# A change to a kernel

A Trainium2 kernel in raw Bass. Each change is traced through the code before it is run; then its result is given, and at the end why.

## The inputs

From the reference program:

~~~python
D_MODEL = 1024
BATCH = 1
SEQ = 512
DEPTH = 1
DEC_BATCH = 8
DEC_SEQ = 4
PAST_LEN = 4096
PAGE_SIZE = 128
HEAD_DIM = 64
NSA_HEADS = 8
NSA_KV_GROUPS = 2
NSA_REP = NSA_HEADS // NSA_KV_GROUPS
NSA_N_BRANCH = 3
CMP_BLOCK = 32
CMP_STRIDE = 16
CMP_SPAN = CMP_BLOCK // CMP_STRIDE
CMP_HIDDEN = 128
SEL_BLOCK = 64
N_SEL = 16
NSA_WINDOW = 512
BLOCKS_PER_PAGE = PAGE_SIZE // SEL_BLOCK
DIL_CONFIGS = ((128, 1), (512, 4), (2048, 16))
N_DIL_GROUPS = 3
DIL_HEADS = 8
SGU_CHUNK = 128
SGU_GROUPS = 8
SGU_WIDTH = SGU_GROUPS * HEAD_DIM
D_FF = 4 * D_MODEL
N_BRANCHES = 3
NSA_Q_W = NSA_HEADS * HEAD_DIM
NSA_KV_W = NSA_KV_GROUPS * HEAD_DIM
DIL_W = DIL_HEADS * HEAD_DIM
COL_SPLITS = (NSA_Q_W, 2 * NSA_N_BRANCH * NSA_KV_W, NSA_N_BRANCH * NSA_HEADS, 3 * N_DIL_GROUPS * DIL_W, 2 * SGU_WIDTH, N_BRANCHES * D_MODEL)
D_IN = sum(COL_SPLITS)
SPLIT_POINTS = tuple(int(c) for c in np.cumsum(COL_SPLITS)[:-1])
BLOCK_Q = 128
SEL_Q_BLOCK = 32
FORCED_SCORE = 1e4
RMS_EPS = 1e-6
~~~

The reference program's inputs, by name, type and shape:

~~~text
x_prompt: float32 [1, 512, 1024]
x_sample: float32 [8, 4, 1024]
cache_cmp_kv: float32 [320, 1, 128, 2, 2, 64]
cache_sel_kv: float32 [320, 1, 128, 2, 2, 64]
cache_win_kv: float32 [8, 1, 512, 2, 2, 64]
cache_dil1_kv: float32 [8, 1, 128, 2, 8, 64]
cache_dil2_kv: float32 [8, 1, 512, 2, 8, 64]
cache_dil3_kv: float32 [8, 1, 2048, 2, 8, 64]
page_table: int32 [8, 32]
norm_mix_g: float32 [1, 1024]
w_in: float32 [1, 1024, 10008]
cmp_pe: float32 [1, 2, 32, 64]
cmp_w1: float32 [1, 2, 2048, 128]
cmp_b1: float32 [1, 2, 128]
cmp_w2: float32 [1, 2, 128, 64]
sgu_ln_g: float32 [1, 512]
sgu_ln_b: float32 [1, 512]
sgu_w: float32 [1, 8, 128, 128]
sgu_b: float32 [1, 8, 128]
w_branch_a: float32 [1, 512, 1024]
w_branch_b: float32 [1, 512, 1024]
w_branch_c: float32 [1, 512, 1024]
w_out: float32 [1, 1024, 1024]
norm_mlp_g: float32 [1, 1024]
w_up: float32 [1, 1024, 4096]
w_down: float32 [1, 4096, 1024]
norm_final_g: float32 [1024]
~~~

## The kernel

This version passes the check below. Parts that the changes do not touch are left out, as marked.

~~~python
from contextlib import ExitStack
import numpy as np
import concourse.bass as bass
from concourse import mybir
F32 = mybir.dt.float32
I32 = mybir.dt.int32
ALU = mybir.AluOpType
ACT = mybir.ActivationFunctionType
AX = mybir.AxisListType
P = 128
D = 1024
KD = D // P
SEQ = 512
B = 8
S = 4
NS = B * S
NT = SEQ + NS
HT = NT // 2
# ... lines 19 to 22 left out
DH = 64
G = 2
R = 4
SCALE = DH ** -0.5
# ... lines 27 to 37 left out
GELU_C = 0.7978845608028654
GELU_A = 0.044715
RMS_EPS = 1e-6
LN_EPS = 1e-5
RING = 9
UNIT = KD * P
# ... lines 44 to 47 left out
C_EPS = C_ONE + P
# ... lines 49 to 67 left out
def shape_constants():
# ... lines 69 to 73 left out
    for at, d in ((C_MC, 1), (C_M4, 4), (C_M16, 16)):
# ... lines 75 to 85 left out
    at = np.arange(P)
# ... lines 87 to 108 left out
    r[:, R_SGU:R_SGU + NS] = (b[:, None] == (np.arange(NS) // S)[None, :]) & (
        s[:, None] <= (np.arange(NS) % S)[None, :])
    return c, r
U_V = 0
U_U = U_V + 4
# ... lines 114 to 120 stand in the diff
def weight_stream(w_in, w_a, w_b, w_c, w_out, w_up, w_down):
    w = np.zeros((N_UNITS, P, UNIT), np.float32)
    def cols(m, c):
        return m[:, c].reshape(-1, P, len(c)).transpose(1, 0, 2)
    def unit(u, m, c):
        w[u].reshape(P, KD, P)[:, :, :len(c)] = cols(m, c)
# ... lines 127 to 132 left out
    at = 1304 + 4608
# ... lines 134 to 136 left out
    for i in range(4):
        w[U_V + i] = v[:, 2 * i:2 * i + 2].reshape(P, UNIT)
    for p in range(4):
        for n in range(9):
            unit(U_DIL + 9 * p + n, w_in, 1304 + n * 512 + P * p + np.arange(P))
# ... lines 142 to 157 stand in the diff
        unit(U_UP + j, w_up, P * j + np.arange(P))
    for j in range(8):
        m = cols(w_down, P * j + np.arange(P))
# ... lines 161 to 184 left out
class Chain:
    def __init__(self, eng, sem):
        self.eng, self.sem, self.n, self.base, self.per = eng, sem, 0, 0, 0
    def on(self, eng):
        self.eng = eng
        return self
    def link(self, ins):
        self.n += 1
        ins.then_inc(self.sem, 1)
        self.wait()
    def count(self, ins):
        self.n += 1
        ins.then_inc(self.sem, 1)
    def wait(self):
        at = self.base + self.n
        hold(self.eng, self.sem, at)
    def enter(self, turn, per):
        self.start, self.per, self.base = self.n, per, turn * per
# ... lines 203 to 206 left out
        self.base = 0
MET = [None, 32]
def hold(eng, sem, value):
    if not isinstance(value, int):
        eng.wait_ge(*MET)
    eng.wait_ge(sem, value)
def trunk(nc, t):
    ctx = ExitStack()
    with ctx:
        def sb(name, shape, stack=ctx, dt=F32):
            return stack.enter_context(nc.sbuf_tensor(name, shape, dt))
        def sem(name):
            return ctx.enter_context(nc.semaphore(name))
        banks = [ctx.enter_context(nc.psum_tensor(f"bank{i}", [P, 512], F32)) for i in range(8)]
# ... lines 221 to 223 left out
        hT = sb("hT", [P, KD, NT])
        oaT = sb("oaT", [P, R, NT])
        obT = sb("obT", [P, 4, NT])
        ocT = sb("ocT", [P, 4, NT])
# ... lines 228 to 230 left out
        bgate = sb("bgate", [P, 2, 3])
        ident = con[:, C_ID:C_ID + P]
        ones = con[:, C_ONE:C_ONE + P]
# ... lines 234 to 240 stand in the diff
        def ring_slot(wr, u):
            return wr[:, u % RING, :]
        class Track:
            put = 0
        bulk = [("dil3", b) for b in range(B)] + [("dil2", b) for b in range(B)] \
            + [("dil1", b) for b in range(B)] + [("win", b) for b in range(B)]
        sent = {"n": 0}
        def bulk_copies(eng, n):
            for name, b in bulk[sent["n"]:sent["n"] + n]:
                src, dst = t["cache_" + name], t["new_" + name]
                w, c = src.shape[1], src.shape[2]
                n_el = (w - S) * c
                if sent["n"] and sent["n"] % 2 == 0:
                    eng.wait_ge(sm["bulk_done"], 16 * sent["n"])
# ... lines 255 to 262 left out
        def load_units(sp, wr, u0, n):
            for u in range(u0, u0 + n):
                if u >= RING:
                    sp.wait_ge(sm["w_used"], u - RING + 1)
                sp.dma_start(ring_slot(wr, u), t["w"][u]).then_inc(w_landed[u % RING], 16)
        def unit_landed(eng, u, turn=0, per=0):
# ... lines 269 to 280 left out
        xk = sb("xk", [P, KD * NT], pc)
        xT = xk[:, :].rearrange("p (k q) -> p k q", k=KD)
# ... lines 283 to 286 left out
        p1 = ExitStack()
# ... lines 288 to 339 left out
        def rms_act(act, ch, src, sqb, n, rstd, squares=True):
# ... lines 341 to 798 left out
        def att_dve(dve, ch, turn, base, widths, nsa, masks, gate=None):
# ... lines 800 to 871 left out
        s_xa = sem("chunk_joined")
# ... lines 873 to 1185 left out
        s_dr = sem("dil_tile_copied")
# ... lines 1187 to 1303 left out
        for gg in range(2):
# ... lines 1305 to 1308 left out
        for gg in range(2):
# ... lines 1310 to 1317 left out
        p4 = ExitStack()
# ... lines 1319 to 1325 left out
        imp = sb("imp", [P, NSEG + 1], p4)
        score = [sb(f"score{i}", [P, NB], p4) for i in range(2)]
        part = sb("part", [P, NB], p4)
        best = sb("best", [P, 8], p4)
# ... lines 1330 to 1335 stand in the diff
        LQ = GB * 3 * 136
        lq = [w1f[:, LQ * i:LQ * i + LQ].rearrange("p (j g c) -> p j g c", j=GB, g=3)
# ... lines 1338 to 1343 stand in the diff
        s_w = sem("window_scores_ready")
        s_wr = sem("window_scores_read")
        s_s = sem("sel_scores_ready")
        s_sr = sem("sel_scores_read")
        s_a = sem("cmp_scores_ready")
# ... lines 1349 to 1352 left out
        s_imr = sem("importance_read")
# ... lines 1354 to 1368 left out
        s_dp = sem("dil_probs_ready")
        s_dt = sem("dil_probsT_written")
        s_dc = sem("dil_probsT_read")
# ... lines 1372 to 1375 left out
        def quad_landed(eng, n):
            for who in range(2):
                got = sum(quad_shares(m)[who] for m in range(n % NQ, n + 1, NQ))
                if quad_shares(n)[who]:
                    eng.wait_ge(s_ql[n % NQ][who], 16 * got)
        def quad_read(eng, n):
            name, gg, c = QUADS[n]
            if name == "win_k":
                eng.wait_ge(s_w, gg + 1)
            elif name == "sel":
                eng.wait_ge(s_s, 8 * gg + c + 1)
            elif name == "sel_v":
                eng.wait_ge(s_e, 10 * gg + c + 1)
# ... lines 1389 to 1394 left out
        def load_quad(eng, engine, who, n):
# ... lines 1396 to 1413 left out
            if name == "win_k":
                src = t["win_k"][b].rearrange("j p n -> p j n")
            elif name == "win_v":
                src = t["win_v"][b].rearrange("j p c n -> p j (c n)")
            elif name == "dil_v":
                src = t["dil_v"][b, :, c, :].rearrange("j p n -> p j n")
            elif c == 0:
                src = t["dil_k0"][b].rearrange("j p n -> p j n")
            else:
                src = t["dil_k12"][b, (c - 1) // 2, (c - 1) % 2].rearrange("j p n -> p j n")
# ... lines 1424 to 1518 left out
        def sel_act(act, gg, c):
            act.wait_ge(s_s, 8 * gg + c + 1)
            act.activation(T[gg][:, 512 * c:512 * c + 512], banks[4 + c % 2][:, :],
                           ACT.Copy).then_inc(s_sr, 1)
# ... lines 1523 to 1543 left out
        def sel_exp_act(act, gg):
            act.wait_ge(s_sm, gg + 1)
            act.activation(T[gg][:, 0:T_NEW + S], T[gg][:, 0:T_NEW + S], ACT.Exp, scale=SCALE,
                           bias=mt[:, gg, 1:2], accum_out=dn[:, gg, 1:2])
            act.activation(T[gg][:, T_NEW + S:T_CMP], T[gg][:, T_NEW + S:T_CMP], ACT.Exp, scale=SCALE,
                           bias=mt[:, gg, 2:3], accum_out=dn[:, gg, 2:3]).then_inc(s_se, 1)
# ... lines 1550 to 1572 left out
        def dil_exp_act(act, gg):
            act.wait_ge(s_dm, gg + 1)
            act.activation(TD[gg][:, :], TD[gg][:, :], ACT.Exp, scale=SCALE, bias=md[:, gg:gg + 1],
                           accum_out=dd[:, gg:gg + 1]).then_inc(s_de, 1)
        def dil_probs_dve(dve, ch, gg):
            dve.wait_ge(s_de, gg + 1)
            ch.link(dve.reciprocal(dd[:, gg:gg + 1], dd[:, gg:gg + 1]))
            dve.tensor_scalar(TD[gg][:, :], TD[gg][:, :], dd[:, gg:gg + 1], None,
                              ALU.mult).then_inc(s_dp, 1)
# ... lines 1582 to 1587 left out
        def flip_pe(pe, gg, k):
            at = 10 * gg + k
            if k in (0, 8, 9):
                pe.wait_ge(s_sp, 3 * gg + (1, 2, 3)[(0, 8, 9).index(k)])
# ... lines 1592 to 1598 stand in the diff
                last = pe.transpose(banks[4 + at % 3][0:m, P * i:P * i + P], T[gg][:, c0:c0 + m], ident)
            last.then_inc(s_ft, 1)
        def flip_act(act, gg, k):
            at = 10 * gg + k
            act.wait_ge(s_ft, at + 1)
            if at >= 3:
                act.wait_ge(s_e, at - 2)
            bank, to = banks[4 + at % 3], pT[:, at % 3, :]
            if k < 9:
                act.activation(to, bank[:, :], ACT.Copy).then_inc(s_fc, 1)
                return
            for i, (c0, m) in enumerate(turns_of(k)):
                last = act.activation(to[0:m, P * i:P * i + P], bank[0:m, P * i:P * i + P], ACT.Copy)
            last.then_inc(s_fc, 1)
# ... lines 1613 to 1641 left out
        def spread_pe(pe, gg):
            pe.wait_ge(s_om, gg + 1)
            pe.wait_ge(s_dc, gg + 1)
            pe.matmul(banks[1][:, 0:64], om[:, :], row[:, R_SPR:R_SPR + 64], start=True,
                      stop=True).then_inc(s_os, 1)
        def spread_act(act, gg):
            act.wait_ge(s_os, gg + 1)
            act.activation(oaT[:, :, SEQ + 16 * gg:SEQ + 16 * gg + 16],
                           banks[1][:, 0:64].rearrange("p (r t) -> p r t", r=R),
                           ACT.Copy).then_inc(s_or, 1)
        def dil_flip_pe(pe, gg):
            pe.wait_ge(s_dp, gg + 1)
            pe.wait_ge(s_dsr, 2)
# ... lines 1655 to 1660 stand in the diff
                                    TD[gg][:, P * c:P * c + m], ident)
            last.then_inc(s_dt, 1)
        def dil_flip_act(act, gg):
            act.wait_ge(s_dt, gg + 1)
            if gg:
                act.wait_ge(s_dvv, 10 * gg)
            for n in range(2):
                act.activation(pTD[:, 512 * n:512 * n + 512], banks[n][:, :], ACT.Copy)
            act.activation(pTD[:, 1024:1152], banks[2][:, 0:P], ACT.Copy)
            act.activation(pTD[0:12, 1152:1280], banks[2][0:12, P:2 * P], ACT.Copy).then_inc(s_dc, 1)
        def dil_values_pe(pe, gg, c):
            if c == 0:
                pe.wait_ge(s_dc, gg + 1)
# ... lines 1674 to 1693 left out
        def dil_spread_pe(pe, gg):
            pe.wait_ge(s_dom, gg + 1)
            pe.wait_ge(s_dc, gg + 1)
# ... lines 1697 to 1699 left out
            last.then_inc(s_dos, 1)
        def dil_spread_act(act, gg):
            act.wait_ge(s_dos, gg + 1)
# ... lines 1703 to 1708 stand in the diff
            def _(sp):
                def load_new(gg):
                    for g in range(3):
# ... lines 1712 to 1726 left out
            @block.gpsimd
            def _(pool):
                for n in range(len(QUADS)):
# ... lines 1730 to 1761 stand in the diff
                ch.count(dve.memset(imp[:, :], 0.0))
                ch.link(dve.memset(qb[:, :, :], 0.0))
                for g in range(G):
# ... lines 1765 to 1801 left out
            def _(pe):
                pe.wait_ge(s_qb, 1)
                cmp_pe(pe)
# ... lines 1805 to 1813 stand in the diff
                    flip_pe(pe, gg, 0)
                    flip_pe(pe, gg, 1)
                    if gg:
                        spread_pe(pe, 0)
                        dil_spread_pe(pe, 0)
                    dil_flip_pe(pe, gg)
# ... lines 1820 to 1827 stand in the diff
        pc.close()
        FACTORS = {1: ("A11", "B11"), 2: ("A12", "B21"), 3: ("S4", "B22"), 4: ("A22", "T4"),
                   5: ("S1", "T1"), 6: ("S2", "T2"), 7: ("S3", "T3")}
        ORDER = (1, 2, 6, 7, 4, 5, 3)
        SEVEN = {2: 1, 6: 2, 7: 3, 4: 4, 5: 6, 3: 7}
        ELEVEN = {2: 2, 6: 3, 7: 4, 4: 8, 5: 10, 3: 11}
        p6 = ExitStack()
        x6 = sb("x6", [P, KD, NT], p6)
        wr7 = sb("wring7", [P, 6, UNIT], p6)
        ws = sb("wsum", [P, 2, 3, 512], p6)
        u7 = sb("u7", [P, 5, HT], p6)
        th = sb("th", [P, 3, 4 * HT], p6)
        acc = sb("acc", [P, NT], p6)
        sqt = sb("sqt", [P, 2, NT], p6)
# ... lines 1842 to 1877 stand in the diff
            if units == 2:
# ... lines 1879 to 1900 stand in the diff
             "T4": cols_of(tm[:, 2, :], 4)}
        def input_sum(dve, b, n):
            out, x, y = {"T1": ("T1", "T3", "B11"), "T2": ("T2", "B22", "T1"),
                         "T3": ("T3", "B22", "T3"), "T4": ("T4", "B21", "T2")}[n]
            return dve.tensor_tensor(b[out], b[x], b[y], ALU.subtract)
        def weight_sum(dve, w, n):
            out, x, y, op = (("S1", "S3", "A22", ALU.add), ("S2", "S1", "A11", ALU.subtract),
                             ("S3", "A11", "S3", ALU.subtract), ("S4", "A12", "S2", ALU.subtract))[n]
            return dve.tensor_tensor(w[out], w[x], w[y], op)
        def product(pe, bank, w, b, k_tiles, first, last):
            for k in range(k_tiles):
                mm = pe.matmul(bank, w[:, P * k:P * k + P], b[:, k, :], start=first and k == 0,
                               stop=last and k == k_tiles - 1)
            return mm
        def made6(eng, at, n):
            if n == 3:
                eng.wait_ge(s_bu, at + 1)
            else:
                eng.wait_ge(s_bm, 6 * at + ORDER.index(n) + 1)
        def sum_of_squares_pe(pe, hf, bank, added, ready, done):
            c = slice(HT * hf, HT * hf + HT)
            pe.wait_ge(*added)
            pe.wait_ge(*ready)
            for m, q in enumerate((acc[:, c], sqt[:, 0, c], sqt[:, 1, c])):
                mm = pe.matmul(bank, ones, q, start=m == 0, stop=m == 2)
            mm.then_inc(done, 1)
        def residual_dve(dve, x, p, p1, scale, s_done, base, made, kept, s_last):
            u2, u3 = u7[:, 0, :], u7[:, 1, :]
            def add(out, a):
                if scale == 1.0:
                    ins = dve.tensor_tensor(out, a, out, ALU.add)
                else:
                    ins = dve.scalar_tensor_tensor(out=out, in0=a, scalar=scale, in1=out,
                                                   op0=ALU.mult, op1=ALU.add)
                ins.then_inc(s_done, 1)
            def read(n):
                dve.wait_ge(s_done, base + n)
# ... lines 1938 to 1949 left out
            dve.tensor_tensor(u2, p[6], p1, ALU.add).then_inc(s_done, 1)
            made(7)
            read(3)
            dve.tensor_tensor(u3, p[7], u2, ALU.add).then_inc(s_done, 1)
# ... lines 1954 to 1977 left out
        def squares_act(act, jp, st):
            for k in (2 * jp, 2 * jp + 1):
                if k >= 3:
                    act.wait_ge(s_xa, 5 * st + k - 2)
                act.activation(acc[:, :] if k == 0 else sqt[:, k % 2, :], x6[:, k, :],
                               ACT.Square).then_inc(s_xs, 1)
        def squares_dve(dve, jp, st):
            for k in (2 * jp, 2 * jp + 1):
                dve.wait_ge(s_xs, 6 * st + k + 1)
                if k:
                    if k > 1:
                        dve.wait_ge(s_xa, 5 * st + k - 1)
                    dve.tensor_tensor(acc[:, :], acc[:, :], sqt[:, k % 2, :], ALU.add
                                      ).then_inc(s_xa, 1)
        def tiles_of_x(jp):
            return [[x6[:, 2 * jp + a, HT * b:HT * b + HT] for b in range(2)] for a in range(2)]
# ... lines 1994 to 2158 stand in the diff
        s_rd = sem("up_product_read")
        s_at = sem("activation_tile_ready")
        flat_h = hT[:, :, :].rearrange("p k q -> p (k q)")
# ... lines 2162 to 2169 left out
        TB = {}
        for g in range(4):
            for name in ("B11", "T3", "B21", "B22"):
                TB[g, name] = cols_of(homes.pop(0), 4)
        for g in range(3):
            for name in ("T1", "T2", "T4"):
# ... lines 2176 to 2182 stand in the diff
            return {"A11": a11, "A12": a12, "S3": a21, "A22": a22, "S1": s[:, 0, :], "S2": s[:, 1, :],
                    "S4": s[:, 2, :]}
        def pair_landed(eng, v):
            for x in range(U7 + 2 * v, U7 + 2 * v + 2):
# ... lines 2187 to 2202 left out
        with nc.Block() as block:
            @block.sync
            def _(sp):
# ... lines 2206 to 2209 left out
                for hf in range(2):
                    for m in range(2 if hf == 0 else 4):
                        n = 4 if hf == 0 else 2
                        sp.wait_ge(sm["h_ready"], 3 * KD + KD * hf + n * m + n)
# ... lines 2214 to 2217 left out
            def _(act):
                def root(n, hf, bank):
                    act.wait_ge(sm["ss_ready"], 2 * n + hf)
                    act.activation(rstd[:, HT * hf:HT * hf + HT], bank[:, 0:HT], ACT.Sqrt,
                                   scale=1.0 / D, bias=con[:, C_EPS:C_EPS + 1]
# ... lines 2223 to 2225 left out
                for n, at in enumerate(FIRST):
                    act.wait_ge(s_pr, n + 1) if n < 3 else act.wait_ge(s_u7, 1)
                    act.activation(u7[:, at, :], first_bank(at), ACT.Relu).then_inc(s_ar, 1)
# ... lines 2229 to 2244 left out
            def _(dve):
# ... lines 2246 to 2268 left out
                def tile_sums(i):
                    b = {n: TB[i // 4, n][:, i % 4, :]
                         for n in ("B11", "T3", "B21", "B22", "T1", "T2", "T4")}
                    for n in ("T1", "T2", "T3", "T4"):
                        ins = input_sum(dve, b, n)
# ... lines 2274 to 2339 left out
                for jp in range(4):
# ... lines 2341 to 2347 left out
                    def made(n):
                        if n == 3:
                            dve.wait_ge(s_u7, 16 + 4 * jp + 4)
                        else:
                            dve.wait_ge(s_dp, DP + 6 * jp + ORDER.index(n) + 1)
# ... lines 2353 to 2358 left out
            def _(pe):
                pair_landed(pe, 0)
                for hf in range(2):
                    for k in range(KD):
                        pe.wait_ge(sm["h_ready"], KD + KD * hf + k + 1)
                        for u in range(2):
                            mm = pe.matmul(first_bank(2 * u + hf), wr7[:, (U7 + u) % 6, P * k:P * k + P],
# ... lines 2366 to 2369 left out
                for i in range(1, 16):
                    w = weight_tiles(i)
                    pair_landed(pe, i)
                    for o, n in enumerate(ORDER):
# ... lines 2374 to 2382 left out
                        if n in (6, 7, 3):
                            pe.wait_ge(s_wt, WT + 4 * (i - 1) + {6: 2, 7: 3, 3: 4}[n])
# ... lines 2385 to 2389 left out
                for jp in range(4):
                    for g in range(4):
# ... lines 2392 to 2394 left out
                        for o, n in enumerate(ORDER):
                            if g == 0:
                                if o == 1:
                                    pe.wait_ge(s_ar, kept(15 + jp))
                                elif o == 0 and jp < 2:
                                    pe.wait_ge(s_rd, up_read(14 + jp, 7))
                                elif o == 0:
                                    pe.wait_ge(s_dr, DR + 11 * (jp - 2) + 11)
                                elif jp == 0:
                                    pe.wait_ge(s_rd, up_read(15, SEVEN[ORDER[o - 1]]))
                                else:
                                    pe.wait_ge(s_dr, DR + 11 * (jp - 1) + ELEVEN[ORDER[o - 1]])
                            if jp == 0 and o == 0:
                                pe.wait_ge(s_at, at_sums(4 * g + 3))
                            if n in (6, 7, 3):
                                pe.wait_ge(s_wt, WT + 4 * (v - 1) + {6: 2, 7: 3, 3: 4}[n])
                            a, b = FACTORS[n]
                            mm = product(pe, prod_bank7(16 + jp, n), w[a], TB[g, b], 4, g == 0,
                                         g == 3)
                            if o == 6:
                                mm.then_inc(s_u7, 1)
                            elif g == 3:
                                mm.then_inc(s_dp, 1)
                            if v == 31 and n in (5, 3):
                                hf = 0 if n == 5 else 1
# ... lines 2420 to 2426 left out
                sp.wait_ge(sm["out_done"], 48 + 16 * 6)
                sp.wait_ge(sm["store_done"], 256)
                sp.wait_ge(sm["bulk_done"], 16 * sent["n"])
# ... lines 2430 to 2436 stand in the diff
       ("w1", (P, 2, 16, HID)), ("w2", (HID, 2, DH)), ("pe_t", (P, 2, 16)), ("b1", (HID, 2)),
       ("page_table", (1, B * PAGES)), ("cmp_pages", (320, P, 256)), ("sel_pages", (320, P, 256)),
       ("win_k", (B, P, 512)), ("win_v", (B, P, 4, P)), ("dil_k0", (B, P, 512)),
       ("dil_k12", (B, 4, 2, P, 512)), ("dil_v", (B, P, 9, 512)),
# ... lines 2441 to 2443 left out
def kernel(x_prompt, x_sample, cache_cmp_kv, cache_sel_kv, cache_win_kv, cache_dil1_kv,
# ... lines 2445 to 2452 left out
    a = {
# ... lines 2454 to 2462 left out
        "bs": np.concatenate([f(sgu_b)[0], np.tile(f(sgu_b)[0, :, :S], (1, B))], 1
# ... lines 2464 to 2479 left out
    for name, shape in _IN:
# ... lines 2481 to 2483 left out
        t[name] = nc.dram_tensor(f"in_{name}", shape, mybir.dt.from_np(v.dtype),
                                 kind="ExternalInput").ap()
# ... lines 2486 to 2508 left out
~~~

## The check

Each version is built for the chip and then run in the instruction-level simulator with its race detector on. The run must end, and the outputs must be finite and agree with the reference within bounds. A version can fail by a data race, a semaphore race, a deadlock, NaN or inf, wrong values, a read of memory that it has not written, or a refusal by the build. The simulator fills memory that was never written with NaN and refuses most reads of bytes that still belong to an earlier tile.

## Change 1, to the kernel above

~~~diff
--- before.py
+++ after.py
@@ -114,7 +114,8 @@
 U_A = U_U + 4
 U_DIL = U_A + 11
 U_MIX = U_DIL + 36
-U_OUT = U_MIX + 36
+U_BR = U_MIX + 24
+U_OUT = U_BR + 12
 U_UP = U_OUT + 8
 U_DN = U_UP + 32
 N_UNITS = U_DN + 32
@@ -142,16 +143,11 @@
     at = 1304 + 4608 + 1024
     rows = np.concatenate([g * 256 + r * DH + d for r in range(R) for g in range(G)])
     br = [w_a[rows], w_b, w_c]
-    u = U_MIX
-    for f in range(13):
-        if f < 12:
-            for h in range(2):
-                unit(u + h, w_in, at + f % 3 * D + P * (2 * (f // 3) + h) + np.arange(P))
-            u += 2
-        if f:
-            w[u] = np.concatenate([cols(br[(f - 1) % 3], P * (2 * ((f - 1) // 3) + h) + np.arange(P))
-                                   for h in range(2)], 1).reshape(P, UNIT)
-            u += 1
+    for f in range(12):
+        two = [P * (2 * (f // 3) + h) + np.arange(P) for h in range(2)]
+        for h in range(2):
+            unit(U_MIX + 2 * f + h, w_in, at + f % 3 * D + two[h])
+        w[U_BR + f] = np.concatenate([cols(br[f % 3], c) for c in two], 1).reshape(P, UNIT)
     for j in range(8):
         w[U_OUT + j] = cols(w_out, P * j + np.arange(P))[:, [0, 2, 4, 6, 1, 3, 5, 7]].reshape(P, UNIT)
     for j in range(32):
@@ -234,7 +230,7 @@
         names = ("const_landed g_landed sq_ready ss_ready std_ready h_ready w_used "
                  "dve_chain act_chain bulk_done out_done store_done".split())
         sm = {n: sem(n) for n in names}
-        x_landed = [sem(f"x_landed{k}") for k in range(KD)]
+        x_landed = [sem(f"input_landed{k}") for k in range(KD)]
         w_landed = [sem(f"w_landed{i}") for i in range(RING)]
         MET[0] = sm["const_landed"]
         dve_chain = Chain(None, sm["dve_chain"])
@@ -1330,6 +1326,7 @@
         mt = sb("mt", [P, 2, 3], p4)
         dn = sb("dn", [P, 2, 3], p4)
         md = sb("md", [P, 2], p4)
+        gst = sb("gst", [P, 2, NT], p4)
         dd = sb("dd", [P, 2], p4)
         om = sb("om", [P, P], p4)
         w1f = w1[:, :, :, :].rearrange("p k j h -> p (k j h)")
@@ -1338,6 +1335,11 @@
               for i in range(2)]
         omD = w1f[:, 2 * LQ:2 * LQ + 512]
         dvn = con[0:3 * S, C_HEAD:C_HEAD + GB * 512].rearrange("p (j n) -> p j n", j=GB)
+        gw = [xk[:, UNIT * i:UNIT * i + UNIT] for i in range(2)]
+        s_gw = [x_landed[4], x_landed[5]]
+        s_gh = sem("gate_half_ready")
+        s_gr = sem("gate_half_read")
+        s_gs = [x_landed[6], x_landed[7]]
         s_ql = [[sem(f"quad_landed{i}"), sem(f"quad_landed_pool{i}")] for i in range(NQ)]
         s_vn = sem("new_values_landed")
         s_qb = sem("queries_ready")
@@ -1592,7 +1594,7 @@
             if at >= 3:
                 pe.wait_ge(s_fc, at - 2)
             elif at == 2:
-                pe.wait_ge(s_imr, 2)
+                pe.wait_ge(s_gr, GATES_K)
             else:
                 pe.wait_ge(s_sr, 16)
             for i, (c0, m) in enumerate(turns_of(k)):
@@ -1655,6 +1657,7 @@
             if gg:
                 pe.wait_ge(s_or, gg)
                 pe.wait_ge(s_dor, gg)
+                pe.wait_ge(s_gr, BEFORE_V[9])
             for c in range(10):
                 m = P if c < 9 else 12
                 last = pe.transpose(banks[c // 4][0:m, P * (c % 4):P * (c % 4) + P],
@@ -1703,6 +1706,52 @@
             act.activation(obT[:, :, SEQ + 16 * gg:SEQ + 16 * gg + 16],
                            banks[2][:, 0:64].rearrange("p (k t) -> p k t", k=4),
                            ACT.Copy).then_inc(s_dor, 1)
+        GATES_K, GATES_V = 24, 24
+        BEFORE_K = [GATES_K * i // 17 for i in range(18)]
+        BEFORE_V = [GATES_K + GATES_V * i // 18 for i in range(19)]
+        def gate_halves(gg, c, keys):
+            if keys:
+                at = c - 1 if gg == 0 else 8 + c
+                n = list(range(BEFORE_K[at], BEFORE_K[at + 1])) if at >= 0 else []
+            else:
+                n = list(range(BEFORE_V[9 * gg + c], BEFORE_V[9 * gg + c + 1])) if c < 9 else []
+            return n[:-1], n[-1:]
+        def gate_bank(h):
+            return banks[6 if h < GATES_K else 0][:, 0:HT]
+        def gate_load(act, u):
+            if u < 2:
+                act.wait_ge(s_a, 1)
+            else:
+                act.wait_ge(s_gh, 2 * u - 2)
+            act.dma_start(gw[u % 2], t["w"][U_MIX + u]).then_inc(s_gw[u % 2], 16)
+        def gate_pe(pe, halves):
+            for h in halves:
+                u, hf = h // 2, h % 2
+                if hf == 0:
+                    pe.wait_ge(s_gw[u % 2], 16 + 16 * (u // 2 + 1))
+                if h == 0:
+                    pe.wait_ge(s_imr, 2)
+                elif h == GATES_K:
+                    pe.wait_ge(s_dc, 1)
+                else:
+                    pe.wait_ge(s_gr, h)
+                for k in range(KD):
+                    mm = pe.matmul(gate_bank(h), gw[u % 2][:, P * k:P * k + P],
+                                   hT[:, k, HT * hf:HT * hf + HT], start=(k == 0), stop=(k == KD - 1))
+                mm.then_inc(s_gh, 1)
+        def gate_act(act, halves):
+            for h in halves:
+                u, hf = h // 2, h % 2
+                if hf == 0 and u >= 2:
+                    act.wait_ge(s_gs[u % 2], 16 + 16 * (u // 2))
+                act.wait_ge(s_gh, h + 1)
+                act.activation(gst[:, u % 2, HT * hf:HT * hf + HT], gate_bank(h), ACT.Tanh, scale=0.5
+                               ).then_inc(s_gr, 1)
+                if hf:
+                    if u + 2 < 24:
+                        gate_load(act, u + 2)
+                    act.wait_ge(s_gr, h + 1)
+                    act.dma_start(t["scr_gates"][u], gst[:, u % 2, :]).then_inc(s_gs[u % 2], 16)
         with nc.Block() as block:
             SECOND = QAT["sel_v", 1, 0]
             @block.sync
@@ -1730,32 +1779,38 @@
                     load_quad(pool, mybir.EngineType.Pool, 1, n)
             @block.scalar
             def _(act):
+                gate_load(act, 0)
+                gate_load(act, 1)
                 cmp_exp_act(act)
-                for c in range(8):
-                    sel_act(act, 0, c)
-                sel_exp_act(act, 0)
-                sel_act(act, 1, 0)
-                dil_exp_act(act, 0)
-                for c in range(1, 8):
-                    sel_act(act, 1, c)
-                for k in range(2):
-                    flip_act(act, 0, k)
-                dil_flip_act(act, 0)
-                for k in range(2, 10):
-                    flip_act(act, 0, k)
-                    if k == 3:
-                        sel_exp_act(act, 1)
-                    if k == 4:
-                        dil_exp_act(act, 1)
-                for k in range(2):
-                    flip_act(act, 1, k)
-                spread_act(act, 0)
-                dil_spread_act(act, 0)
-                dil_flip_act(act, 1)
-                for k in range(2, 10):
-                    flip_act(act, 1, k)
+                for gg in range(2):
+                    for c in range(9):
+                        mid, end = gate_halves(gg, c, True)
+                        gate_act(act, mid)
+                        if c < 8:
+                            sel_act(act, gg, c)
+                        gate_act(act, end)
+                        if gg and c == 4:
+                            sel_exp_act(act, 0)
+                            dil_exp_act(act, 0)
+                for gg in range(2):
+                    for k in range(2):
+                        flip_act(act, gg, k)
+                    if gg:
+                        spread_act(act, 0)
+                        dil_spread_act(act, 0)
+                    dil_flip_act(act, gg)
+                    for c in range(10):
+                        if c < 8:
+                            flip_act(act, gg, c + 2)
+                        mid, end = gate_halves(gg, c, False)
+                        gate_act(act, mid + end)
+                        if gg == 0 and c == 4:
+                            sel_exp_act(act, 1)
+                            dil_exp_act(act, 1)
                 spread_act(act, 1)
                 dil_spread_act(act, 1)
+                for i in range(2):
+                    act.wait_ge(s_gs[i], 16 + 16 * 12)
             @block.vector
             def _(dve):
                 ch = dve_chain.on(dve)
@@ -1805,9 +1860,12 @@
                 for gg in range(2):
                     window_pe(pe, gg)
                     for c in range(9):
+                        mid, end = gate_halves(gg, c, True)
                         dil_step_pe(pe, gg, c)
+                        gate_pe(pe, mid)
                         if c < 8:
                             sel_pe(pe, gg, c)
+                        gate_pe(pe, end)
                         if gg == 0 and c == 0:
                             importance_pe(pe)
                 for gg in range(2):
@@ -1820,8 +1878,10 @@
                     for c in range(10):
                         if c < 8:
                             flip_pe(pe, gg, c + 2)
+                        mid, end = gate_halves(gg, c, False)
                         values_pe(pe, gg, c)
                         dil_values_pe(pe, gg, c)
+                        gate_pe(pe, mid + end)
                 spread_pe(pe, 1)
                 dil_spread_pe(pe, 1)
         p4.close()
@@ -1842,36 +1902,26 @@
         pA = ExitStack()
         mT = sb("mT", [P, KD, NT], pA)
         tm = sb("tm", [P, 3, 4 * HT], pA)
-        tb = sb("tb", [P, 3, 3, 2 * HT], pA)
-        gm = sb("gm", [P, 2, 4, HT], pA)
+        GM = 4
+        gm = sb("gm", [P, GM, 2, NT], pA)
         s_x6 = sem("x_again_landed")
         s_bu = sem("merge_pair_used")
         s_bm = sem("merge_product_ready")
         s_bk = sem("merge_first_product_kept")
         s_bs = sem("merge_product_read")
         s_wm = sem("merge_weight_sums_ready")
-        s_tm = sem("merge_input_sums_ready")
-        s_gt = sem("merge_gates_ready")
+        s_gl = [x_landed[i] for i in range(GM)]
+        s_bt = sem("branch_tile_ready")
+        s_br = sem("branch_tile_read")
         s_mt = sem("merged_ready")
         s_xs = sem("x_square_ready")
         s_xa = sem("x_square_added")
         s_xl6 = sem("last_square_ready")
-        SEQ6 = []
-        for f in range(13):
-            SEQ6 += [("g", f)] if f < 12 else []
-            SEQ6 += [("b", f - 1)] if f else []
-        SEQ6 += [("o", f) for f in range(4)]
-        UNIT6 = [0]
-        for kind, f in SEQ6:
-            UNIT6 += [UNIT6[-1] + (1 if kind == "b" else 2)]
-        BASE6 = [0]
-        for kind, f in SEQ6:
-            BASE6 += [BASE6[-1] + (11 if kind == "o" else 7)]
         def stream_landed(eng, x):
             s = x % 6
-            eng.wait_ge(w_landed[s], 16 * (-(-(U_MIX - s) // RING) + x // 6 + 1))
+            eng.wait_ge(w_landed[s], 16 * (-(-U_MIX // RING) - (s >= 1) + x // 6 + 1))
         def load_stream(sp, x):
-            sp.dma_start(wr7[:, x % 6, :], t["w"][U_MIX + x]).then_inc(w_landed[x % 6], 16)
+            sp.dma_start(wr7[:, x % 6, :], t["w"][U_BR + x]).then_inc(w_landed[x % 6], 16)
         def prod_bank(at, n):
             return banks[(ORDER.index(n) - at) % 8][:, 0:HT]
         def parts(x, units, m):
@@ -1879,22 +1929,15 @@
                 a, b = wr7[:, x % 6, :], wr7[:, (x + 1) % 6, :]
                 return a[:, 0:512], a[:, 512:1024], b[:, 0:512], b[:, 512:1024]
             return tuple(wr7[:, x % 6, 256 * i:256 * i + 256] for i in range(4))
-        def weights6(at):
-            kind, f = SEQ6[at]
-            a11, a12, a21, a22 = parts(UNIT6[at], 1 if kind == "b" else 2, at)
-            n = 256 if kind == "b" else 512
-            s = [ws[:, at % 2, i, 0:n] for i in range(3)]
+        def weights6(f):
+            a11, a12, a21, a22 = parts(12 + 2 * f, 2, f)
+            s = [ws[:, f % 2, i, :] for i in range(3)]
             return {"A11": a11, "A12": a12, "S3": a21, "A22": a22, "S1": s[0], "S2": s[1], "S4": s[2]}
         def cols_of(ap, k):
             return ap.rearrange("p (k q) -> p k q", k=k)
         H = {"B11": hT[:, 0:4, 0:HT], "T3": hT[:, 0:4, HT:NT], "B21": hT[:, 4:8, 0:HT],
              "B22": hT[:, 4:8, HT:NT], "T1": cols_of(th[:, 0, :], 4), "T2": cols_of(th[:, 1, :], 4),
              "T4": cols_of(th[:, 2, :], 4)}
-        BR = []
-        for i, src in enumerate((oaT, obT, ocT)):
-            BR += [{"B11": src[:, 0:2, 0:HT], "T3": src[:, 0:2, HT:NT], "B21": src[:, 2:4, 0:HT],
-                    "B22": src[:, 2:4, HT:NT], "T1": cols_of(tb[:, i, 0, :], 2),
-                    "T2": cols_of(tb[:, i, 1, :], 2), "T4": cols_of(tb[:, i, 2, :], 2)}]
         mP = mT[:, :, :].rearrange("p (j two) q -> p j two q", two=2)
         M = {"B11": mP[:, :, 0, 0:HT], "T3": mP[:, :, 0, HT:NT], "B21": mP[:, :, 1, 0:HT],
              "B22": mP[:, :, 1, HT:NT], "T1": cols_of(tm[:, 0, :], 4), "T2": cols_of(tm[:, 1, :], 4),
@@ -1994,165 +2037,137 @@
         with nc.Block() as block:
             @block.sync
             def _(sp):
-                for x in range(6):
+                def load_gates(f):
+                    for h in range(2):
+                        sp.dma_start(gm[:, f % GM, h, :], t["scr_gates"][2 * f + h]
+                                     ).then_inc(s_gl[f % GM], 16)
+                for x in range(3):
                     load_stream(sp, x)
-                for k in range(KD):
-                    sp.dma_start(x6[:, k, :], t["xT"][:, k, :]).then_inc(s_x6, 16)
-                for x in range(6, 50):
-                    sp.wait_ge(s_bu, max(at for at in range(28) if UNIT6[at] <= x - 6) + 1)
+                for f in range(2):
+                    load_gates(f)
+                for x in range(3, 6):
                     load_stream(sp, x)
+                for f in range(2, GM):
+                    load_gates(f)
+                for x in range(6, 26):
+                    sp.wait_ge(s_bu, x - 5 if x < 18 else 12 + (x - 18) // 2 + 1)
+                    load_stream(sp, x)
+                    if x < 14:
+                        sp.wait_ge(s_br, 4 * (x - 5) + 1)
+                        load_gates(x - 2)
+                    if x < 14 and x >= 6 + 0:
+                        sp.dma_start(x6[:, x - 6, :], t["xT"][:, x - 6, :]).then_inc(s_x6, 16)
             @block.scalar
             def _(act):
-                for at, (kind, f) in enumerate(SEQ6):
-                    made6(act, at, 1)
-                    if at:
-                        act.wait_ge(s_bs, BASE6[at - 1] + (3 if SEQ6[at - 1][0] == "o" else 2))
-                    act.activation(u7[:, 4, :], prod_bank(at, 1), ACT.Copy).then_inc(s_bk, 1)
-                    if kind == "g":
-                        for q, n in ((0, 1), (2, 4), (3, 5), (1, 7)):
-                            act.wait_ge(s_bs, BASE6[at] + n)
-                            g = gm[:, f % 2, q, :]
-                            act.activation(g, g, ACT.Tanh, scale=0.5).then_inc(s_gt, 1)
-                    elif kind == "o" and f < 3:
-                        act.wait_ge(s_bs, BASE6[at] + 11)
+                for f in range(4):
+                    act.wait_ge(s_bm, 6 * f + 1)
+                    if f:
+                        act.wait_ge(s_bs, 11 * (f - 1) + 3)
+                    act.activation(u7[:, 4, :], prod_bank(f, 1), ACT.Copy).then_inc(s_bk, 1)
+                    if f < 3:
+                        act.wait_ge(s_bs, 11 * f + 11)
                         squares_act(act, f, 0)
             @block.vector
             def _(dve):
                 ch = dve_chain.on(dve)
-                def weight_sum6(at, n):
-                    if at >= 24 + 4:
-                        return
-                    w = weights6(at)
+                def weight_sum6(f, n):
                     if n == 0:
-                        for x in range(UNIT6[at], UNIT6[at + 1]):
+                        for x in range(12 + 2 * f, 14 + 2 * f):
                             stream_landed(dve, x)
-                        if at >= 2:
-                            dve.wait_ge(s_bu, at - 1)
+                        if f >= 2:
+                            dve.wait_ge(s_bu, 12 + f - 1)
                     elif n in (1, 3):
-                        dve.wait_ge(s_wm, 4 * at + (n + 1) // 2)
-                    weight_sum(dve, w, n).then_inc(s_wm, 1)
-                def input_sums(b, at, names=("T1", "T2", "T3", "T4")):
-                    for n in names:
-                        if n in ("T2", "T4"):
-                            dve.wait_ge(s_tm, at + {"T2": 1, "T4": 2}[n])
-                        input_sum(dve, b, n).then_inc(s_tm, 1)
-                input_sums(H, 0, ("T1", "T2"))
-                weight_sum6(0, 0)
-                weight_sum6(0, 1)
-                input_sums(H, 0, ("T3",))
-                weight_sum6(0, 2)
-                input_sums(H, 0, ("T4",))
-                weight_sum6(0, 3)
-                for at, (kind, f) in enumerate(SEQ6):
-                    base = BASE6[at]
-                    p = {n: prod_bank(at, n) for n in ORDER}
-                    u2, u3, c1, c2, p1 = (u7[:, n, :] for n in range(5))
-                    if kind == "o":
-                        for n in range(4):
-                            weight_sum6(at + 1, n)
-                        if f == 0:
-                            dve.wait_ge(s_x6, 16 * KD)
-                        else:
-                            squares_dve(dve, f - 1, 0)
-                        residual_dve(dve, tiles_of_x(f), p, p1, 0.5, s_bs, base,
-                                     lambda n: made6(dve, at, n), (s_bk, at + 1),
-                                     s_xl6 if f == 3 else None)
-                        continue
+                        dve.wait_ge(s_wm, 4 * f + (n + 1) // 2)
+                    weight_sum(dve, weights6(f), n).then_inc(s_wm, 1)
+                for f in range(12):
                     jp, i = f // 3, f % 3
-                    m = [[mT[:, 2 * jp + a, HT * b:HT * b + HT] for b in range(2)] for a in range(2)]
-                    g = [gm[:, f % 2, q, :] for q in range(4)]
-                    def to(q, c):
-                        return g[q] if kind == "g" else c
-                    def gated(q, c, n):
-                        if kind == "g":
-                            return
-                        dve.wait_ge(s_gt, 4 * f + {0: 1, 2: 2, 3: 3, 1: 4}[q])
-                        dve.wait_ge(s_bs, base + n)
-                        out = m[q // 2][q % 2]
-                        ins = dve.scalar_tensor_tensor(out=out if i == 0 else c, in0=g[q], scalar=1.0,
-                                                       in1=c, op0=ALU.add, op1=ALU.mult)
-                        if i == 0:
-                            ch.count(ins)
-                            return
-                        ch.link(ins)
-                        ins = dve.tensor_tensor(out, out, c, ALU.add)
-                        if i == 2:
-                            ins.then_inc(s_mt, 1)
-                        else:
-                            ch.count(ins)
-                    dve.wait_ge(s_bk, at + 1)
-                    made6(dve, at, 2)
-                    dve.tensor_tensor(to(0, c1), p[2], p1, ALU.add).then_inc(s_bs, 1)
-                    weight_sum6(at + 1, 0)
-                    gated(0, c1, 1)
-                    made6(dve, at, 6)
-                    dve.tensor_tensor(u2, p[6], p1, ALU.add).then_inc(s_bs, 1)
-                    weight_sum6(at + 1, 1)
-                    made6(dve, at, 7)
-                    dve.wait_ge(s_bs, base + 2)
-                    dve.tensor_tensor(u3, p[7], u2, ALU.add).then_inc(s_bs, 1)
-                    weight_sum6(at + 1, 2)
-                    made6(dve, at, 4)
-                    dve.wait_ge(s_bs, base + 3)
-                    dve.tensor_tensor(to(2, c2), p[4], u3, ALU.add).then_inc(s_bs, 1)
-                    weight_sum6(at + 1, 3)
-                    gated(2, c2, 4)
-                    made6(dve, at, 5)
-                    dve.tensor_tensor(to(3, c1), p[5], u3, ALU.add).then_inc(s_bs, 1)
-                    dve.tensor_tensor(u2, p[5], u2, ALU.add).then_inc(s_bs, 1)
-                    gated(3, c1, 5)
-                    made6(dve, at, 3)
-                    dve.wait_ge(s_bs, base + 6)
-                    dve.tensor_tensor(to(1, c2), p[3], u2, ALU.add).then_inc(s_bs, 1)
-                    gated(1, c2, 7)
-                    if at < 2:
-                        for n in range(2 * at, min(2 * at + 2, 3)):
-                            input_sums(BR[n], 4 + 4 * n)
-                    if kind == "b" and i == 2:
+                    dve.wait_ge(s_gl[f % GM], 16 + 32 * (f // GM + 1))
+                    for q, (h, b) in enumerate(((0, 0), (1, 0), (0, 1), (1, 1))):
+                        dve.wait_ge(s_bt, 3 * f + q + 1) if q < 3 else dve.wait_ge(s_bu, f + 1)
+                        c = slice(HT * b, HT * b + HT)
+                        g, m = gm[:, f % GM, h, c], mT[:, 2 * jp + h, c]
+                        dve.scalar_tensor_tensor(
+                            out=m if i == 0 else g, in0=g, scalar=1.0,
+                            in1=banks[4 * (f % 2) + q][:, 0:HT], op0=ALU.add,
+                            op1=ALU.mult).then_inc(s_br, 1)
+                        if i:
+                            dve.wait_ge(s_br, 4 * f + q + 1)
+                            ins = dve.tensor_tensor(m, m, g, ALU.add)
+                            if i == 2:
+                                ins.then_inc(s_mt, 1)
+                            else:
+                                ch.count(ins)
+                    if i == 1:
+                        ch.wait()
+                    if i == 2:
                         b = {n: M[n][:, jp, :] for n in M}
-                        for n, name in enumerate(("T1", "T2", "T3", "T4")):
+                        for name in ("T1", "T2", "T3", "T4"):
                             if name != "T3":
                                 dve.wait_ge(s_mt, 8 * jp + {"T1": 4, "T2": 5, "T4": 6}[name])
                             input_sum(dve, b, name).then_inc(s_mt, 1)
+                    if f == 10:
+                        for n in range(4):
+                            weight_sum6(0, n)
+                for f in range(4):
+                    if f < 3:
+                        for n in range(4):
+                            weight_sum6(f + 1, n)
+                    if f == 0:
+                        dve.wait_ge(s_x6, 16 * KD)
+                    else:
+                        squares_dve(dve, f - 1, 0)
+                    def made(n):
+                        if n == 3:
+                            dve.wait_ge(s_bu, 12 + f + 1)
+                        else:
+                            dve.wait_ge(s_bm, 6 * f + ORDER.index(n) + 1)
+                    residual_dve(dve, tiles_of_x(f), {n: prod_bank(f, n) for n in ORDER}, u7[:, 4, :],
+                                 0.5, s_bs, 11 * f, made, (s_bk, f + 1), s_xl6 if f == 3 else None)
             @block.tensor
             def _(pe):
-                for at, (kind, f) in enumerate(SEQ6):
-                    w = weights6(at)
-                    for x in range(UNIT6[at], UNIT6[at + 1]):
+                for f in range(12):
+                    stream_landed(pe, f)
+                    src = (oaT, obT, ocT)[f % 3]
+                    for q, (h, b) in enumerate(((0, 0), (1, 0), (0, 1), (1, 1))):
+                        if f >= 2:
+                            pe.wait_ge(s_br, 4 * (f - 2) + q + 1)
+                        for k in range(4):
+                            mm = pe.matmul(banks[4 * (f % 2) + q][:, 0:HT],
+                                           wr7[:, f % 6, 512 * h + P * k:512 * h + P * k + P],
+                                           src[:, k, HT * b:HT * b + HT], start=(k == 0), stop=(k == 3))
+                        mm.then_inc(s_bt if q < 3 else s_bu, 1)
+                for f in range(4):
+                    w = weights6(f)
+                    for x in range(12 + 2 * f, 14 + 2 * f):
                         stream_landed(pe, x)
                     for o, n in enumerate(ORDER):
-                        if o == 0 and at > 1:
-                            pe.wait_ge(s_bs, BASE6[at - 1])
-                        elif o == 1 and at:
-                            pe.wait_ge(s_bk, at)
-                        elif o > 1 and at:
-                            last = ELEVEN if SEQ6[at - 1][0] == "o" else SEVEN
-                            pe.wait_ge(s_bs, BASE6[at - 1] + last[ORDER[o - 1]])
+                        if f == 0:
+                            if n in (1, 2, 6, 7, 4):
+                                pe.wait_ge(s_mt, 24 + {1: 1, 2: 2, 6: 6, 7: 7, 4: 8}[n])
+                        elif o == 0 and f > 1:
+                            pe.wait_ge(s_bs, 11 * (f - 1))
+                        elif o == 1:
+                            pe.wait_ge(s_bk, f)
+                        elif o > 1:
+                            pe.wait_ge(s_bs, 11 * (f - 1) + ELEVEN[ORDER[o - 1]])
                         if n in (6, 7, 3):
-                            pe.wait_ge(s_wm, 4 * at + {6: 2, 7: 3, 3: 4}[n])
-                        if at == 0 and n in (6, 7, 4):
-                            pe.wait_ge(s_tm, {6: 2, 7: 3, 4: 4}[n])
-                        elif kind == "b" and f < 3 and n == 6:
-                            pe.wait_ge(s_tm, 4 + 4 * f + 4)
-                        elif kind == "o" and f == 0 and n in (1, 2, 6, 7, 4):
-                            pe.wait_ge(s_mt, 24 + {1: 1, 2: 2, 6: 6, 7: 7, 4: 8}[n])
+                            pe.wait_ge(s_wm, 4 * f + {6: 2, 7: 3, 3: 4}[n])
                         a, b = FACTORS[n]
-                        rhs = H if kind == "g" else BR[f % 3] if kind == "b" else M
-                        product(pe, prod_bank(at, n), w[a], rhs[b], 2 if kind == "b" else 4, True, True
+                        product(pe, prod_bank(f, n), w[a], M[b], 4, True, True
                                 ).then_inc(s_bu if n == 3 else s_bm, 1)
-                        if at == 27 and n in (5, 3):
+                        if f == 3 and n in (5, 3):
                             hf = 0 if n == 5 else 1
-                            sum_of_squares_pe(pe, hf, banks[5 if hf else 4][:, 0:HT], (s_xa, 5),
+                            sum_of_squares_pe(pe, hf, banks[4 + hf][:, 0:HT], (s_xa, 5),
                                               (s_xl6, hf + 1), sm["ss_ready"])
         pA.close()
         p7 = ExitStack()
         QT = 4 * HT
         a7 = sb("aT", [P, 14, QT], p7)
         rstd = th[:, 0, 0:NT]
-        s_dp, DP = s_bm, 6 * 28
-        s_dr, DR = s_bs, BASE6[28]
-        s_wt, WT = s_wm, 4 * 28
-        s_ar, AR = s_bk, 28
+        s_dp, DP = s_bm, 24
+        s_dr, DR = s_bs, 44
+        s_wt, WT = s_wm, 16
+        s_ar, AR = s_bk, 4
         s_u7 = sem("ffn_pair_used")
         s_th = sem("hidden_sums_ready")
         s_pr = sem("up_product_ready")
@@ -2176,7 +2191,7 @@
                 TB[g, name] = cols_of(homes.pop(0), 4)
         for name in ("T1", "T2", "T4"):
             TB[3, name] = cols_of(late.pop(0), 4)
-        U7 = U_UP - U_MIX
+        U7 = U_UP - U_BR
         def weight_tiles(v):
             a11, a12, a21, a22 = parts(U7 + 2 * v, 2, v)
             s = ws[:, v % 2, :, :]
@@ -2430,7 +2445,7 @@
 _OUTS = [("yT", (P, KD, NT)), ("kvT", (P, 6, SEQ)), ("kvS", (P, 6, NS)), ("dilT", (4, P, 6, SEQ)),
          ("new_win", (B, 512, 256)), ("new_dil1", (B, 128, 1024)), ("new_dil2", (B, 512, 1024)),
          ("new_dil3", (B, 2048, 1024)), ("sgu_v", (NS, 512))]
-_SCRATCH = [("scr_gate", (B, G, S, R, 3)), ("scr_v", (NS, 2, P))]
+_SCRATCH = [("scr_gates", (24, P, NT)), ("scr_gate", (B, G, S, R, 3)), ("scr_v", (NS, 2, P))]
 _IN = [("xT", (P, KD, NT)), ("con", (P, C_END)), ("row", (P, R_END)), ("norm_g", (P, 3, KD)),
        ("w", (N_UNITS, P, UNIT)), ("ln_g", (1, 512)), ("ln_b", (1, 512)), ("wsT", (P, 8, P)),
        ("ws4", (NS, 8, NS)), ("bs", (2, 4, P + NS)), ("half", (2, P)),
~~~

### Trace

1. Hunks in order.
 - Unit table: `U_BR = U_MIX + 24`, `U_OUT = U_BR + 12`.
 - `weight_stream`: 24 gate units, then 12 branch units.
 - `x_landed` semaphores get new names.
 - Phase 4 adds `gst`, `gw` over `xk`, and `s_gh`, `s_gr`; it reuses `x_landed[4..7]`.
 - `flip_pe` at 2 waits `s_gr` 24. `dil_flip_pe` for gg 1 also waits `s_gr` 36.
 - New gate helpers use banks 6 and 0.
 - The scalar stream is reordered and the tensor stream gains gate work.
 - Phase 6 drops `tb`, reshapes `gm`, drops `SEQ6` and its tables, and adds `s_bt`, `s_br`, `s_gl`.
 - New sync, scalar, vector and tensor bodies, and new bases DP, DR, WT, AR and U7.
 - DRAM scratch `scr_gates`.

2. Unit numbers. U_A = 8, U_DIL = 19, U_MIX = 55, U_BR = 79, U_OUT = 91: 24 + 12 equals the old 36. Gate unit `U_MIX + 2f + h` holds columns `f % 3 * D + 128(2(f//3)+h)`. The branch unit holds h at 512h and k at 128k, and `wr7[:, f % 6, 512 * h + P * k:...]` indexes it the same way. The layout agrees.

3. Does `stream_landed` start at the right base? The old count was ceil((55-s)/9): 7 for s=0, 6 for s=1..5. The new `-(-U_MIX // RING) - (s >= 1)` gives 7 and 6. Equal.

4. Gate schedule. BEFORE_K = 0,1,2,4,5,7,...,22,24. Keys use at = -1..7 for gg 0 and 8..16 for gg 1, so all 24 halves are issued once. BEFORE_V runs 24,25,26,28,...,48, with BEFORE_V[9] = 36. Both engines call the same split, mid before the sel step and end after it, so their orders match.

5. Weight slots. `gate_load(2)` waits `s_gh` 2, both halves of unit 0; u=23 waits 44, both halves of unit 21. PE waits `s_gw` at 32 for u=0 and 16+192 for u=23. A base of 16 per x semaphore fits one x load each; those lines are left out. `gw` takes 2048 of 4352 columns of `xk`, in bounds. Loads of u<2 wait `s_a` 1. Which phase 4 tile, if any, shares `xk`, and how often `s_a` counts, is left out.

6. Staging. Half h of unit u writes `gst[:, u % 2]`. For u=2 the wait is `s_gs[0]` 32, so store 0 has finished; the store itself waits `s_gr` h+1. Stores on one semaphore never overlap. The tail waits 16+192 on both, all 24 stores, so the phase 6 loads of `scr_gates` see landed data after the block ends.

7. Bank 6. h=0 waits `s_imr` 2, later h wait `s_gr` h, and PE and ACT take turns. Flip at 2 waits 24, the last key half, which also implies the importance read that its old wait named. Could `s_imr` 2 come too late? h=0 is issued at gg 0, c=1, after `importance_pe` at c=0. The vector order lies in lines left out.

8. Bank 0. h=24 waits `s_dc` 1. Can h=36, whose only bank wait is `s_gr` 36, overwrite the gg 1 dilated transposes? PE runs `dil_values_pe(pe, 1, 0)` first, and that holds `pe.wait_ge(s_dc, gg + 1)`, which is 2. In the other direction the transposes wait `s_gr` 36. Spreads use banks 1 and 2; the value banks are not printed.

9. The scalar reorder. `sel_exp_act(act, 0)` and `dil_exp_act(act, 0)` now come after gg 1, c=4. If the vector stream did `dil_probs_dve` of 0 before work that PE waits for ahead of gg 1, c=4, PE would stall and ACT with it. The printed lines do not fix that order. In the value loop, `sel_exp_act(act, 1)` follows flip 6; of the probabilities, flips 8 and 9 of gg 0 need only `s_sp` 2 and 3, from gg 0. No printed cycle.

10. Phase 6 branch products. Banks are 4(f%2)+q, and PE for f>=2 waits `s_br` 4(f-2)+q+1: f=2, q=0 waits 1; f=11, q=3 waits 40. DVE waits `s_bt` 3f+q+1, or `s_bu` f+1 for q=3. Each has one PSUM input. 272 fp32 fit one bank.

11. Does a gate load overwrite a tile still being added? x=6 loads f=4 over f=0 at `s_br` 5; f=0 has no add. x=7 waits 9, the first multiply of f=2, which follows `ch.wait()` after f=1. x=8 waits 13, the multiply of f=3; between, `s_mt` 4 was awaited, all four adds of f=2. x=13 waits 33 and f=7 ended with `ch.wait()`. `s_gl` waits 48, 80, 112 and each round adds 32. Closed on both paths.

12. `m` accumulation: the f=1 add waits `s_br` 5 or more, after all f=0 writes. The f=2 add follows `ch.wait()`. T1, T2, T4 wait 4, 5, 6 of 8jp, so the in-place T3 comes after T1's read.

13. Ring: x=6 waits `s_bu` 1, x=17 waits 12, x=18 and 19 wait 13, x=25 waits 16. U7 = 20, so six feed-forward units (20..25) are loaded. x6 loads number 8 and match `16 * KD`. At x=13 sync waits for f=8's first multiply, which needs unit 8 and gates 8, loaded at x=8 and x=10. Progress holds; the vector wait on units 12 and 13 comes at f=10.

14. Output products, f=0: banks 0..6. `s_mt` 25 is the q=0 add of f=11, after every read of banks 0..3; bank 4 comes at 32, after all reads of f=11. B21 is q=1, count 26; T2, T3, T4 are 30, 31, 32. f=1 starts in bank 7, already read. f=2 takes bank 6 after `s_bs` 11. f=3 uses 5,6,7,0,1,2,3; the square sums in banks 4 and 5 await `s_xl6`.

15. Totals: `s_bm` 24, `s_bs` 44, `s_wm` 16, `s_bk` 4, equal to DP, DR, WT, AR. Removed `s_tm`, `s_gt` and `BASE6` have no printed user left. `made6` remains but is not called. Phase 6 no longer changes `hT` in place, and the gates, now computed in phase 4, read plain values.

16. Space: phase 6 drops 19584 B of `tb` and adds 8704 B of `gm`. Phase 4 grows by 4352 B; its total cannot be formed.

17. Weighing: every printed count and order closes. The riskiest new access is the gate product in bank 0 at h=36, closed by `pe.wait_ge(s_dc, gg + 1)`. The residual risk is a hang from the unseen vector order against the moved exponentials, then an unseen tile over `xk`. The forecast is a pass.

Verdict before the run: it passes the check (chance of passing: 72 in 100).

### Result

The version passed the check. It also gave the right result on a Trainium2 chip.

## Why change 1 passed

A near version failed with a semaphore race:

~~~text
SemaphoreRace: Activation (I-11979) waits for semaphore $193 gate_tile_stored >= 16, which can be met by Activation (I-11965) (incremented it to 16) and also by Activation (I-11975) (incremented it to 32): on hardware the wait may pass after either.
~~~

From that version to this one:

~~~diff
--- before.py
+++ after.py
@@ -1340,5 +1340,5 @@
         s_gh = sem("gate_half_ready")
         s_gr = sem("gate_half_read")
-        s_gs = sem("gate_tile_stored")
+        s_gs = [x_landed[6], x_landed[7]]
         s_ql = [[sem(f"quad_landed{i}"), sem(f"quad_landed_pool{i}")] for i in range(NQ)]
         s_vn = sem("new_values_landed")
@@ -1744,5 +1744,5 @@
                 u, hf = h // 2, h % 2
                 if hf == 0 and u >= 2:
-                    act.wait_ge(s_gs, 16 * (u - 1))
+                    act.wait_ge(s_gs[u % 2], 16 + 16 * (u // 2))
                 act.wait_ge(s_gh, h + 1)
                 act.activation(gst[:, u % 2, HT * hf:HT * hf + HT], gate_bank(h), ACT.Tanh, scale=0.5
@@ -1752,5 +1752,5 @@
                         gate_load(act, u + 2)
                     act.wait_ge(s_gr, h + 1)
-                    act.dma_start(t["scr_gates"][u], gst[:, u % 2, :]).then_inc(s_gs, 16)
+                    act.dma_start(t["scr_gates"][u], gst[:, u % 2, :]).then_inc(s_gs[u % 2], 16)
         with nc.Block() as block:
             SECOND = QAT["sel_v", 1, 0]
@@ -1810,5 +1810,6 @@
                 spread_act(act, 1)
                 dil_spread_act(act, 1)
-                act.wait_ge(s_gs, 16 * 24)
+                for i in range(2):
+                    act.wait_ge(s_gs[i], 16 + 16 * 12)
             @block.vector
             def _(dve):
@@ -1904,5 +1905,5 @@
         GM = 4
         gm = sb("gm", [P, GM, 2, NT], pA)
-        s_x6 = x_landed[6]
+        s_x6 = sem("x_again_landed")
         s_bu = sem("merge_pair_used")
         s_bm = sem("merge_product_ready")
@@ -2053,5 +2054,5 @@
                     load_stream(sp, x)
                     if x < 14:
-                        sp.wait_ge(s_br, 4 * (x - 5))
+                        sp.wait_ge(s_br, 4 * (x - 5) + 1)
                         load_gates(x - 2)
                     if x < 14 and x >= 6 + 0:
@@ -2113,5 +2114,5 @@
                             weight_sum6(f + 1, n)
                     if f == 0:
-                        dve.wait_ge(s_x6, 16 + 16 * KD)
+                        dve.wait_ge(s_x6, 16 * KD)
                     else:
                         squares_dve(dve, f - 1, 0)
~~~

The place most easily broken is the two-slot staging tile `gst`. Its store to `scr_gates` must finish reading a slot before the next Tanh overwrites it. Two stores can be in flight, one per slot, so a wait for one of them alone must tell them apart.

The near version counted both on one `s_gs`. At u = 2, `act.wait_ge(s_gs, 16 * (u - 1))` asks for 16. The message says I-11965 (to 16) or I-11975 (to 32) can meet it; these are likely the stores of u = 0 and u = 1.

The passing version uses `s_gs[u % 2]` and waits `16 + 16 * (u // 2)`. That is 32 for u = 2 (one x load plus one store) and 192 for u = 22 (one x load plus eleven stores). The next store on that semaphore is issued only after this wait, so one set of increments alone can meet it. The tail asks 208 of each, for 12 stores each.

The deciding rule comes from the message. The Trainium skill's DMA page agrees for the chip: up to 16 engines finish independently, so two DMAs in flight on one semaphore can reach a threshold before the earlier has landed. The passing version ran correctly on a chip; no chip run of the near version is shown.

The trace in hindsight. The forecast was right. Step 6 decided it: the wait of 32 at u = 2, "Stores on one semaphore never overlap", and the tail of 208 on both semaphores. Steps 5, 7, 8, 9 and 16 left doubts on unprinted lines: a tile over `xk`, the `s_a` count, the vector order, the value banks and the space total. The pass settles that the build found room, that the vector order does not deadlock against the moved exponentials, and that the checker saw no conflict on `xk` or bank 0.

To carry over. When a change stages DMA stores through alternating slots and a wait must tell them apart, check that slots whose stores can be in flight together have separate semaphores, and that a second DMA on one semaphore that the wait for the first does not count is ordered after that wait or after the first's increments.
